# A change to a kernel

A Trainium2 kernel in Tile. Each change is traced through the code before it is run; then its result is given, and at the end why.

## The inputs

From the reference program:

~~~python
D_MODEL = 1024
BATCH = 1
SEQ = 512
DEPTH = 1
DEC_BATCH = 1
DEC_SEQ = 256
PAST_LEN = 128
D_MIX = D_MODEL
D_RG = D_MIX // 2
D_ML = D_MIX - D_RG
RG_BLOCKS = 8
RG_BW = D_RG // RG_BLOCKS
RG_C = 8.0
RG_CONV = 4
ML_HEADS = 4
ML_HD = D_ML // ML_HEADS
ML_CHUNK = 128
D_FF = 3 * D_MODEL
FFN_CONV = 3
N_GATE = 4 * ML_HEADS
N_IN = 2 * D_RG + 4 * D_ML + N_GATE
SPLITS = [D_RG, 2 * D_RG, 2 * D_RG + D_ML, 2 * D_RG + 2 * D_ML, 2 * D_RG + 3 * D_ML, 2 * D_RG + 4 * D_ML]
EPS = 1e-6
kernel_name = "hybrid_rglru_mlstm_bidir_encoder"
_drawn_inputs = setup_inputs
def setup_inputs(seed: int = 0) -> dict:
    key = jax.random.key(seed)
    ks = jax.random.split(key, 24)
    nrm = jax.random.normal
    f_base = jnp.linspace(3.0, 6.0, ML_HEADS)
    u = jax.random.uniform(ks[11], (DEPTH, 2, D_RG), minval=0.9, maxval=0.999)
    pa = u ** (1.0 / RG_C)
    return {
        "x_prompt": nrm(ks[0], (BATCH, SEQ, D_MODEL), jnp.float32),
        "x_sample": nrm(ks[1], (DEC_BATCH, DEC_SEQ, D_MODEL), jnp.float32),
        "norm1_g": 1.0 + 0.02 * nrm(ks[2], (DEPTH, D_MODEL)),
        "w_in": nrm(ks[3], (DEPTH, D_MODEL, N_IN)) * D_MODEL ** -0.5,
        "b_gates": 0.1 * nrm(ks[4], (DEPTH, 4, ML_HEADS)) + jnp.array([0.0, 1.0, 0.0, 1.0])[:, None] * f_base[None, :],
        "rg_conv_w": nrm(ks[5], (DEPTH, RG_CONV, D_RG)) * RG_CONV ** -0.5,
        "rg_conv_b": 0.01 * nrm(ks[6], (DEPTH, D_RG)),
        "rg_wa": nrm(ks[7], (DEPTH, 2, RG_BLOCKS, RG_BW, RG_BW)) * RG_BW ** -0.5,
        "rg_ba": 0.01 * nrm(ks[8], (DEPTH, 2, D_RG)),
        "rg_wx": nrm(ks[9], (DEPTH, 2, RG_BLOCKS, RG_BW, RG_BW)) * RG_BW ** -0.5,
        "rg_bx": 0.01 * nrm(ks[10], (DEPTH, 2, D_RG)),
        "rg_lambda": jnp.log(pa) - jnp.log1p(-pa),
        "ml_norm_g": 1.0 + 0.02 * nrm(ks[12], (DEPTH, D_ML)),
        "w_out": nrm(ks[13], (DEPTH, D_MIX, D_MODEL)) * D_MIX ** -0.5,
        "norm2_g": 1.0 + 0.02 * nrm(ks[14], (DEPTH, D_MODEL)),
        "w_up": nrm(ks[15], (DEPTH, D_MODEL, 2 * D_FF)) * D_MODEL ** -0.5,
        "ffn_conv_w": nrm(ks[16], (DEPTH, FFN_CONV, 2 * D_FF)) * FFN_CONV ** -0.5,
        "ffn_conv_b": 0.01 * nrm(ks[17], (DEPTH, 2 * D_FF)),
        "w_down": nrm(ks[18], (DEPTH, D_FF, D_MODEL)) * D_FF ** -0.5,
        "final_g": 1.0 + 0.02 * nrm(ks[19], (D_MODEL,)),
    }
def setup_inputs(seed=0):
    import zlib
    import numpy as np
    out = dict(_drawn_inputs(seed))
    spreads = {}
    factors = {'rg_ba': 64.0,
     'rg_bx': 64.0,
     'ml_norm_g': 7.636,
     'norm2_g': 4.007,
     'ffn_conv_b': 8.0,
     'final_g': 8.033,
     'rg_conv_b': 3.073}
    for name, (base, spread) in spreads.items():
        noise = np.random.default_rng([zlib.crc32(name.encode()), seed]).standard_normal(out[name].shape)
        drawn = base * np.exp(spread * noise) if base else spread * noise
        out[name] = __import__('jax').numpy.asarray(drawn.astype(out[name].dtype))
    for name, factor in factors.items():
        out[name] = (out[name] * factor).astype(out[name].dtype)
    return out
~~~

## The kernel

This version passes the check below. Parts that the changes do not touch are left out, as marked.

~~~python
from contextlib import ExitStack
import concourse.bass as bass
import concourse.tile as tile
from concourse import mybir
from concourse._compat import with_exitstack
from concourse.masks import make_identity
F32 = mybir.dt.float32
F32R = mybir.dt.float32r
I32 = mybir.dt.int32
AF = mybir.ActivationFunctionType
ALU = mybir.AluOpType
MUL, ADD, SUB, MAX, MIN = ALU.mult, ALU.add, ALU.subtract, ALU.max, ALU.min
P = 128
D = 1024
T1, T2 = 512, 256
NT = (T1 + T2) // P
NP = T1 + T2
HV = ((0, T1), (T1, NP))
EPS = 1e-6
SEQS = ((0, 4), (4, 6))
BIG = 1.0e30
HT = NP // 2
PTOK = (0, 3, 1, 4, 2, 5)
TAIL = 4
RG_W = (7.0, 4.0, 16.0)
ML_W = (2.0, 2.5, 2.0, 2.5)
LOOK = 2
@with_exitstack
def kernel_body(
    ctx: ExitStack,
    tc: tile.TileContext,
    x_tok: bass.AP,
    x_T: bass.AP,
    w_fm: bass.AP,
    w_first: bass.AP,
    w_tm: bass.AP,
    w_o: bass.AP,
    w_rg: bass.AP,
    w_out: bass.AP,
    w_up: bass.AP,
    w_down: bass.AP,
    g1: bass.AP,
    cols: bass.AP,
    b_gates: bass.AP,
    ml_g: bass.AP,
    g2: bass.AP,
    fin_g: bass.AP,
    out: bass.AP,
):
    nc = tc.nc
    V, A, G, PE = nc.vector, nc.scalar, nc.gpsimd, nc.tensor
    cst = ctx.enter_context(tc.tile_pool(name="cst", bufs=1))
    wpool = ctx.enter_context(tc.tile_pool(name="wpool", bufs=14))
    gran = ctx.enter_context(tc.tile_pool(name="gran", bufs=7))
    tiny = ctx.enter_context(tc.tile_pool(name="tiny", bufs=4))
    psb = ctx.enter_context(tc.tile_pool(name="psb", bufs=2, space=bass.MemoryType.PSUM))
    pss = ctx.enter_context(tc.tile_pool(name="pss", bufs=4, space=bass.MemoryType.PSUM))
    dram = ctx.enter_context(tc.tile_pool(name="dram", bufs=1, space=bass.MemoryType.DRAM))
    ctx.enter_context(tc.manual_schedule(engines={mybir.EngineType.PE, mybir.EngineType.SP}))
    def big_ps():
        return psb.tile([P, 1024], F32, tag="big", name="big")
    def sm_ps():
        return pss.tile([P, 512], F32, tag="sm", name="sm")
    def granule(name):
        return gran.tile([P, 4, NP], F32, tag="g", name=name)
    def r32(ap):
        return ap.bitcast(F32R)
    def wtile(name):
        return wpool.tile([P, 1056], F32, tag="u", name=name)
    def rawtile(name):
        return wpool.tile([P, 1056], F32, tag="raw", name=name, bufs=3)
    units = {}
    order = []
    def plan(key, src, n):
        order.append((key, src, n))
    issued = [0]
    def issue_to(i):
        while issued[0] < min(i, len(order)):
            key, src, n = order[issued[0]]
            issued[0] += 1
            if n is None:
                units[key] = src()
                continue
            raw = rawtile("w_raw")
            nc.sync.dma_start(raw[:, 0:n], src)
            if key[0] == "gw":
                t = wtile("w_gw")
                hi, lo = t[:, 0:n], t[:, 528 : 528 + n]
            else:
                hi, lo = wtile("w_hi")[:, 0:n], wtile("w_lo")[:, 0:n]
            A.activation(r32(hi), raw[:, 0:n], AF.Copy)
            G.tensor_tensor(r32(lo), raw[:, 0:n], hi, op=SUB)
            units[key] = (r32(hi), r32(lo))
    def unit(*key, look=LOOK):
        i = [o[0] for o in order].index(key)
        issue_to(i + 1 + look)
        return units.pop(key)
    plan(("v", 0, 0), w_tm[0, 0], 1056)
    plan(("v", 0, 1), w_tm[0, 1], 1056)
    plan(("gw", 0), w_rg[0], 512)
    plan(("gw", 1), w_rg[1], 512)
# ... lines 102 to 112 left out
    def up_set(j):
        g, v = rawtile("w_g"), rawtile("w_v")
        nc.sync.dma_start(g[:, 0:1024], w_up[j])
        nc.sync.dma_start(v[:, 0:1024], w_up[24 + j])
        a11, a12 = g[:, 0:512], g[:, 512:1024]
        a21, a22 = v[:, 0:512], v[:, 512:1024]
        st = wpool.tile([P, 1536], F32, tag="S", name="w_S", bufs=1)
        s2, s4, s3 = (st[:, 512 * i : 512 * i + 512] for i in range(3))
        gh, gl = wtile("w_gh"), wtile("w_gl")
        A.activation(r32(gh[:, 0:1024]), g[:, 0:1024], AF.Copy)
        G.tensor_tensor(r32(gl[:, 0:1024]), g[:, 0:1024], gh[:, 0:1024], op=SUB)
        V.tensor_tensor(s3, a11, a21, op=SUB)
        G.tensor_tensor(a21, a21, a22, op=ADD)
        V.tensor_tensor(s2, a21, a11, op=SUB)
        V.tensor_tensor(s4, a12, s2, op=SUB)
        sh, sl = wtile("w_sh"), wtile("w_sl")
        A.activation(r32(sh[:, 0:1024]), st[:, 0:1024], AF.Copy)
        G.tensor_tensor(r32(sl[:, 0:1024]), st[:, 0:1024], sh[:, 0:1024], op=SUB)
        vh, vl = wtile("w_vh"), wtile("w_vl")
        A.activation(r32(vh[:, 0:1024]), v[:, 0:1024], AF.Copy)
        G.tensor_tensor(r32(vl[:, 0:1024]), v[:, 0:1024], vh[:, 0:1024], op=SUB)
        s3t = wtile("w_s3")
        A.activation(r32(s3t[:, 0:512]), s3, AF.Copy)
        G.tensor_tensor(r32(s3t[:, 528:1040]), s3, s3t[:, 0:512], op=SUB)
        def half(h, l, i):
            return r32(h[:, 512 * i : 512 * i + 512]), r32(l[:, 512 * i : 512 * i + 512])
        return {1: half(gh, gl, 0), 2: half(gh, gl, 1), 6: half(sh, sl, 0), 3: half(sh, sl, 1),
                5: half(vh, vl, 0), 4: half(vh, vl, 1), 7: (r32(s3t[:, 0:512]), r32(s3t[:, 528:1040]))}
    for j in range(24):
        plan(("up", j), (lambda j=j: up_set(j)), None)
    for h in range(2):
        for k in range(24):
            plan(("down", h, k), w_down[k], 1024)
    def fm_mms(ps, wh, wl, xh, xl, first, last, halves=(0, 1)):
        seq = [(wh, xh), (wh, xl), (wl, xh)]
        for i, (w, x) in enumerate(seq):
            for hf in halves:
                lo, hi = HV[hf]
                dst = ps[hf][:, 0 : hi - lo] if isinstance(ps, tuple) else ps[:, lo:hi]
                PE.matmul(
                    dst,
                    lhsT=w,
                    rhs=x[:, lo:hi],
                    start=first and i == 0,
                    stop=last and i == 2,
                )
    g1c = cst.tile([P, 8], F32, name="g1c")
    nc.scalar.dma_start(g1c[:], g1)
    ones = cst.tile([P, P], F32, name="ones")
    V.memset(ones[:], 1.0)
    warm = sm_ps()
    for _ in range(8):
        PE.matmul(warm[:, 0:P], lhsT=ones[:], rhs=ones[:], start=True, stop=True)
    pre = cst.tile([P, 1], F32, name="pre")
    A.activation(pre[:], ones[:, 0:1], AF.Copy)
    x0, w0 = wtile("xraw"), rawtile("wraw")
    nc.sync.dma_start(x0[:, 0:T1], x_T[0, :, 0:T1])
    nc.sync.dma_start(w0[:, 0:P], w_first[0, :, 0:P])
    nc.sync.dma_start(x0[:, T1:NP], x_T[0, :, T1:NP])
    nc.sync.dma_start(w0[:, P:384], w_first[0, :, P:384])
    col = cst.tile([P, cols.shape[1]], F32, name="col")
    names = [("cw", 16), ("cb", 4), ("ba", 8), ("bx", 8), ("lam", 8), ("fw", 144), ("fb", 48)]
    off, cs = 0, {}
    for nm, n in names:
        cs[nm] = col[:, off : off + n]
        off += n
    bg = cst.tile([P, 16], F32, name="bg")
    ident = cst.tile([P, P], F32, name="ident")
    make_identity(nc, ident[:])
    tri, msk = [], []
    for d in range(2):
        sgn = 1 if d == 0 else -1
        t = cst.tile([P, P], F32, name=f"tri{d}")
        G.memset(t[:], 1.0)
        G.affine_select(t[:], t[:], pattern=[[sgn, P]], compare_op=ALU.is_ge, fill=0.0,
                        base=0, channel_multiplier=-sgn)
        tri.append(t)
        m = cst.tile([P, P], F32, name=f"msk{d}")
        G.memset(m[:], 0.0)
        G.affine_select(m[:], m[:], pattern=[[sgn, P]], compare_op=ALU.is_ge, fill=BIG,
                        base=0, channel_multiplier=-sgn)
        msk.append(m)
    def rsqrt(ss, n, inv, out_tile):
        x = tiny.tile([P, n], F32, tag="nx", name="nx")
        V.tensor_scalar(x[:], ss, inv, EPS, op0=MUL, op1=ADD)
        y = out_tile
        V.tensor_scalar(y.bitcast(I32), x[:].bitcast(I32), -0.5, float(0x5F3759DF), op0=MUL, op1=ADD)
        for _ in range(3):
            t = tiny.tile([P, n], F32, tag="nt", name="nt")
            V.tensor_tensor(t[:], y, y, op=MUL)
            V.scalar_tensor_tensor(t[:], t[:], -0.5, x[:], op0=MUL, op1=MUL)
            V.scalar_tensor_tensor(y, t[:], 1.5, y, op0=ADD, op1=MUL)
    def log1pexp_nabs(f, n):
        na = tiny.tile([P, n], F32, tag=f"l0{n}", name="na", bufs=1)
        V.tensor_scalar(na[:], f, -1.0, None, op0=MUL)
        V.tensor_tensor(na[:], na[:], f, op=MIN)
        y = tiny.tile([P, n], F32, tag=f"l1{n}", name="ly", bufs=1)
        A.activation(y[:], na[:], AF.Exp)
        w = tiny.tile([P, n], F32, tag=f"l2{n}", name="lw", bufs=1)
# ... lines 212 to 214 left out
        s = tiny.tile([P, n], F32, tag=f"l3{n}", name="ls", bufs=1)
# ... lines 216 to 225 left out
    def XH(k):
        return r32(xgh[k // 4][:, k % 4, :])
    def XL(k):
        return r32(xgl[k // 4][:, k % 4, :])
    ps3 = [big_ps(), big_ps(), (sm_ps(), sm_ps())]
    for k in range(8):
        if k:
            raww, raw = rawtile("wraw"), wtile("xraw")
            nc.sync.dma_start(raww[:, 0:384], w_first[k])
            nc.sync.dma_start(raw[:, 0:NP], x_T[k])
            if k == 2:
                nc.sync.dma_start(col[:], cols)
                nc.sync.dma_start(bg[:], b_gates.to_broadcast([P, 16]))
        else:
            raww, raw = w0, x0
        gk = g1c[:, k : k + 1]
        whl = wtile("whl")
        whi, wlo = whl[:, 0:384], whl[:, 512:896]
        xcuts, wcuts = (HV, ((0, P), (P, 384))) if k == 0 else (((0, NP),), ((0, 384),))
        for (a, b), (c, d) in zip(xcuts, wcuts):
            A.activation(XH(k)[:, a:b], raw[:, a:b], AF.Copy, scale=gk)
            if k:
                A.activation(r32(whi[:, c:d]), raww[:, c:d], AF.Copy)
            else:
                V.tensor_copy(r32(whi[:, c:d]), raww[:, c:d])
            V.scalar_tensor_tensor(XL(k)[:, a:b], raw[:, a:b], gk, xgh[k // 4][:, k % 4, a:b], op0=MUL, op1=SUB)
            G.tensor_tensor(r32(wlo[:, c:d]), raww[:, c:d], whi[:, c:d], op=SUB)
        A.activation(raw[:, 0:NP], raw[:, 0:NP], AF.Square)
        if k:
            V.tensor_tensor(x0[:, 0:NP], x0[:, 0:NP], raw[:, 0:NP], op=ADD)
        for m in range(3):
            if k == 7 and m == 1:
                sps = sm_ps()
                for t in range(NT):
                    PE.matmul(sps[:, t : t + 1], lhsT=x0[:, t * P : (t + 1) * P], rhs=ones[:, 0:1],
                              start=True, stop=True)
            w_ = [r32(t[:, m * P : (m + 1) * P]) for t in (whi, wlo)]
            fm_mms(ps3[m], *w_, XH(k), XL(k), k == 0, k == 7)
    issue_to(2)
    c4 = cst.tile([P, 8], F32, name="c4")
    c4m2 = cst.tile([P, 8], F32, name="c4m2")
    hba = cst.tile([P, 16], F32, name="hba")
    def rg_consts():
        L = log1pexp_nabs(cs["lam"], 8)
        V.tensor_scalar(c4[:], cs["lam"], -1.0, 0.0, op0=MUL, op1=MAX)
        V.tensor_tensor(c4[:], c4[:], L[:], op=ADD)
        V.tensor_scalar(c4m2[:], c4[:], -4.0, None, op0=MUL)
        V.tensor_scalar(c4[:], c4[:], 2.0, None, op0=MUL)
        V.tensor_scalar(hba[:, 0:8], cs["ba"], 0.5, None, op0=MUL)
        V.tensor_scalar(hba[:, 8:16], cs["bx"], 0.5, None, op0=MUL)
    rstd = cst.tile([P, NT], F32, name="rstd")
    rsqrt(sps[:, 0:NT], NT, 1.0 / D, rstd[:])
    rg_consts()
    rstdh = cst.tile([P, NT], F32, name="rstdh")
    V.tensor_scalar(rstdh[:], rstd[:], 0.5, None, op0=MUL)
    R = cst.tile([P, NP], F32, name="R")
# ... lines 282 to 285 left out
        live = True
# ... lines 287 to 302 left out
        for _ in f_stream:
            pass
    def fm_tile(m):
        hi, lo = unit("fm", m)
        ps = big_ps()
        for k in range(8):
            fm_mms(ps, hi[:, k * P : (k + 1) * P], lo[:, k * P : (k + 1) * P], XH(k), XL(k), k == 0, k == 7)
            if k < 7:
                yield 0.98
        return ps
    hs = granule("hs")
    rgstack = ExitStack()
    rgp = rgstack.enter_context(tc.tile_pool(name="rgp", bufs=11))
    def rtile(name):
        return rgp.tile([P, NP], F32, tag="rt", name=name)
    def parts(ps):
        if isinstance(ps, tuple):
            return tuple((lo, hi, p[:, 0 : hi - lo]) for (lo, hi), p in zip(HV, ps))
        return ((0, NP, ps[:, 0:NP]),)
    def rg_evac(i, ps):
        for lo, hi, p in parts(ps):
            V.tensor_tensor(hs[:, i, lo:hi], p, R[:, lo:hi], op=MUL)
    def rg_front(i):
        xs = hs[:, i, :]
# ... lines 327 to 340 left out
        hi, lo = gw
# ... lines 342 to 379 left out
    def rg_stream():
# ... lines 381 to 395 left out
        for i in range(4):
            xc, xh, xl = nxt
            gw = unit("gw", i)
            t2 = rgp.tile([P, 2, NP], F32, tag="t2", name="t2", bufs=2)
# ... lines 400 to 417 left out
    gt = cst.tile([P, NT, 16], F32, name="gt")
# ... lines 419 to 437 left out
    def dch(t, d):
        return t[:, 32 * d : 32 * d + 24].rearrange("p (c h) -> p c h", h=4)
    LF = cst.tile([P, 64], F32, name="LF")
    LI = cst.tile([P, 64], F32, name="LI")
    Bc = cst.tile([P, 64], F32, name="Bc")
    Ac = cst.tile([P, 64], F32, name="Ac")
    row = cst.tile([1, 64 * 4], F32, name="row")
    ML, DR, MP, BL = (row[:, 64 * i : 64 * i + 64] for i in range(4))
    AT = cst.tile([64, P], F32, name="AT")
    am = cst.tile([64, 1], F32, name="am")
    DEC = cst.tile([P, 64], F32, name="DEC")
    WG = cst.tile([P, 64], F32, name="WG")
    mcol = cst.tile([64, 1], F32, name="mcol")
    CM = cst.tile([64, P], F32, name="CM")
    WI = cst.tile([64, P], F32, name="WI")
    EM = cst.tile([P, 64], F32, name="EM")
    md = dram.tile([64, P], F32, name="md")
    wd = dram.tile([64, P], F32, name="wd")
    def rv(t, d, cl):
        t = dch(t, d)
        if len(cl) == 1:
            return t[:, cl[0], :]
        return t[:, cl[0] : cl[1] + 1 : cl[1] - cl[0], :]
    def gate_stream():
# ... lines 462 to 467 left out
        L = log1pexp_nabs(LF[:], 64)
# ... lines 469 to 499 left out
        V.tensor_tensor(DR, MP, ML, op=SUB)
# ... lines 501 to 521 left out
    mlp = {}
    mlstack = ExitStack()
    def stile(name):
        return mlp["p"].tile([P, 516], F32, tag="s", name=name)
    def hv(t):
        return t[:, 0:512].rearrange("p (h e) -> p h e", h=4)
    def ktok(c):
        if c in kts:
            return kts.pop(c)
        ps = sm_ps()
        for h in range(4):
            PE.transpose(ps[:, h * P : (h + 1) * P], kT[:, h, c * P : c * P + P], ident[:])
        kt = stile("ktok")
        A.activation(kt[:, 0:512], ps[:], AF.Copy)
        return kt
    def pair_ps(c, d):
        if d == 0 and c < 3:
            return sm_ps(), sm_ps(), None
        t = big_ps()
        return t[:, 0:512], t[:, 512:1024], t[:]
    def vweight(c, d):
        q0 = 32 * d + 4 * c
        vw = stile("vw")
        vwv = vw[:, 0:516].rearrange("p (h e) -> p h e", h=4)
        wg = WG[:, q0 : q0 + 4].rearrange("p (h o) -> p h o", o=1)
        G.tensor_tensor(vwv, v[c], wg.to_broadcast([P, 4, P + 1]), op=MUL)
        return vwv
# ... lines 549 to 574 left out
        G.tensor_tensor(hv(m), hv(m), mk.to_broadcast([P, 4, P]), op=ADD)
# ... lines 576 to 583 left out
    def scores(c, ms):
        sp = sm_ps()
        p0 = c * P
        for h in range(4):
            PE.matmul(sp[:, h * P : (h + 1) * P], lhsT=kT[:, h, p0 : p0 + P], rhs=qT[:, h, p0 : p0 + P],
                      start=True, stop=True)
        for m in ms:
            V.tensor_tensor(m[:, 0:512], m[:, 0:512], sp[:], op=MUL)
    def head_out(c, d, m, wq, C, hc):
        q0 = 32 * d + 4 * c
        nps = pair_ps(c, 0)
        for h in range(4):
            o = (h % 2) * (P + 1)
            PE.matmul(nps[h // 2][:, o : o + P + 1], lhsT=m[:, h * P : (h + 1) * P], rhs=v[c][:, h, :],
                      start=True, stop=C is None)
            if C is not None:
                PE.matmul(nps[h // 2][:, o : o + P + 1], lhsT=wq[:, h * P : (h + 1) * P],
                          rhs=C[:, h * 129 : h * 129 + 129], start=False, stop=True)
        rd = tiny.tile([P, 4], F32, tag="rd", name="rd")
        if nps[2] is None:
            nv = [nps[b][:, 0:258].rearrange("p (j e) -> p j e", j=2) for b in range(2)]
            for b in range(2):
                den = nv[b][:, :, P]
                V.tensor_tensor(rd[:, 2 * b : 2 * b + 2], den, EM[:, q0 + 2 * b : q0 + 2 * b + 2], op=MAX)
                V.scalar_tensor_tensor(rd[:, 2 * b : 2 * b + 2], den, -1.0, rd[:, 2 * b : 2 * b + 2], op0=MUL, op1=MAX)
        else:
            nv4 = nps[2].rearrange("p (b e) -> p b e", b=2)[:, :, 0:258].rearrange("p b (j e) -> p b j e", j=2)
            nv = [nv4[:, b] for b in range(2)]
# ... lines 612 to 617 left out
        for h in range(4):
            b, j = divmod(h, 2)
            dst = hc[:, h * P : (h + 1) * P]
            if d == 0:
                V.tensor_scalar(dst, nv[b][:, j, 0:P], rd[:, h : h + 1], None, op0=MUL)
            else:
                V.scalar_tensor_tensor(dst, nv[b][:, j, 0:P], rd[:, h : h + 1], dst, op0=MUL, op1=ADD)
    def head_norm(hc):
        mlg = mlp["g"]
        ssh = tiny.tile([P, 4], F32, tag="ssh", name="ssh")
        for h in range(4):
            j_ = tiny.tile([P, P], F32, tag="junk", name="junk", bufs=1)
            A.activation(j_[:], hc[:, h * P : (h + 1) * P], AF.Square, accum_out=ssh[:, h : h + 1])
        rs = tiny.tile([P, 4], F32, tag="rs", name="rs")
        rsqrt(ssh[:], 4, 1.0 / P, rs[:])
        for h in range(4):
            V.scalar_tensor_tensor(hc[:, h * P : (h + 1) * P], hc[:, h * P : (h + 1) * P], rs[:, h : h + 1],
                                   mlg[:, h * P : (h + 1) * P], op0=MUL, op1=MUL)
    def ml_stream():
        yield "rg"
        mlp["p"] = mlstack.enter_context(tc.tile_pool(name="ml", bufs=22))
        mlg = stile("mlg")
        mlp["g"] = mlg
        nc.scalar.dma_start(mlg[:, 0:512], ml_g.to_broadcast([P, 512]))
        V.tensor_scalar(mlg[:, 0:512], mlg[:, 0:512], 0.5, None, op0=MUL)
        yield "k"
        for s0, s1 in SEQS:
            C = None
            for c in range(s1 - 1, s0, -1):
# ... lines 647 to 651 left out
                C = state_step(c, 1, kt, vwv, C)
# ... lines 653 to 655 left out
        def prepare(c):
            upd = c not in (3, 5)
            return [weights_of(c, 0), weights_of(c, 1)], (vweight(c, 0) if upd else None)
        nxt = prepare(0)
        yield 1.0
# ... lines 661 to 664 left out
        for c in range(NT):
            if c in (0, 4):
                Cf = None
            cur, vwv = nxt
            hc = stile("h")
            if c + 1 < NT:
                nxt = prepare(c + 1)
            yield ML_W[2]
            head_out(c, 0, *cur[0], Cf, hc)
            yield ML_W[0]
            if vwv is not None:
                Cf = state_step(c, 0, kt, vwv, Cf)
            yield ML_W[1]
            head_out(c, 1, *cur[1], Cb.get(c), hc)
            if c + 1 < NT:
                if nxt[1] is not None:
                    kt = ktok(c + 1)
                scores(c + 1, [nxt[0][0][0], nxt[0][1][0]])
            head_norm(hc)
            hml.append(hc)
            done.add(f"h{c}")
            yield ML_W[3]
    def o_tile(c, j, us, tail):
        p0 = c * P
        ps = sm_ps()
        terms = [(k, i) for k in range(8) for i in range(3)]
        if tail:
            terms = [(k, 1) for k in range(8)] + [(k, i) for k in range(8) for i in (0, 2)]
        for n, (k, i) in enumerate(terms):
            hi, lo = us[k // 4]
            w = lo if i == 2 else hi
            x = XL(k) if i == 1 else XH(k)
            o = (k % 4) * 256
            PE.matmul(ps[:, 0:256], lhsT=x[:, p0 : p0 + P], rhs=w[:, o : o + 256], start=n == 0, stop=n == 23)
            if n == 11:
                yield 1.32
        ot = stile("ot")
        A.activation(ot[:, 0:256], ps[:, 0:256], AF.Tanh, scale=rstdh[:, c : c + 1])
        opend.append((c, j, ot))
        yield 1.32
    opend = []
    def fill_stream():
        yield from v_group(0)
        ps = yield from fm_tile(3)
# ... lines 709 to 725 left out
        for i in range(0, 4, 2):
            gg = []
            for j in range(2):
                ps = yield from fm_tile(12 + i + j)
                t = wtile("gg")
                V.tensor_tensor(t[:, 0:NP], ps[:, 0:NP], R[:], op=MUL)
                gg.append(t)
                yield 0.98
            for j in range(2):
                A.activation(gg[j][:, 0:NP], gg[j][:, 0:NP], AF.Gelu_apprx_tanh)
                V.tensor_tensor(hs[:, i + j, :], hs[:, i + j, :], gg[j][:, 0:NP], op=MUL)
        for j in range(2):
            us = [unit("o", 2 * j + i) for i in range(2)]
            for c in range(NT):
                while len(opend) >= 4:
                    yield None
                yield from o_tile(c, j, us, j == 1 and c == NT - 1)
    def main_stream():
        yield from rg_stream()
        yield from gate_stream()
        yield from ml_stream()
    def apply_ready():
        for e in list(opend):
            c, j, ot = e
            if f"h{c}" in done:
                dst = hml[c][:, 256 * j : 256 * j + 256]
                V.scalar_tensor_tensor(dst, ot[:, 0:256], 1.0, dst, op0=ADD, op1=MUL)
                opend.remove(e)
    def fill_with_apply():
        for cost in fill_stream():
            apply_ready()
            yield cost
# ... lines 758 to 760 left out
    for i in range(4):
        A.activation(r32(mh0[:, i, :]), hs[:, i, :], AF.Copy)
        V.tensor_tensor(r32(ml0[:, i, :]), hs[:, i, :], mh0[:, i, :], op=SUB)
    x2 = [[None, None] for _ in range(NT)]
    def evac(c, hf, ps):
        if x2[c][hf] is None:
            x2[c][hf] = stile("x2")
            nc.sync.dma_start(x2[c][hf][:, 0:512], x_tok[c, :, hf * 512 : hf * 512 + 512])
        xx = x2[c][hf][:, 0:512]
        V.tensor_tensor(xx, ps[:, 0:512], xx, op=ADD)
        return xx
    def tm_mms(ps, acts, units, hf, first=True, last=True):
        n = len(units)
        for k in range(n):
            (ah, al), (wh, wl) = acts[k], units[k]
            for i, (a, w) in enumerate(((ah, wh), (al, wh), (ah, wl))):
                PE.matmul(ps[:, 0:512], lhsT=a, rhs=w[:, hf * 512 : hf * 512 + 512],
                          start=first and k == 0 and i == 0, stop=last and k == n - 1 and i == 2)
    def square(c, i, xx, n):
        if i == 0:
            sums[c] = tiny.tile([P, 4], F32, tag="s2", name="s2")
        j_ = stile("sq")
        A.activation(j_[:, 0:n], xx, AF.Square, accum_out=sums[c][:, i : i + 1])
    sums = {}
    def tok_rstd(c):
        s2 = sums.pop(c)
        pre = tiny.tile([P, 3], F32, tag="pre", name="pre")
        V.tensor_scalar(pre[:, 0:1], s2[:, 0:1], 1.0 / D, EPS, op0=MUL, op1=ADD)
        last = s2[:, 1:2]
        rt = tiny.tile([P, 3], F32, tag="rt", name="rt")
        A.activation(rt[:, 0:1], last, AF.Sqrt, bias=pre[:, 0:1], scale=1.0 / D)
        V.tensor_scalar(pre[:, 2:3], last, 1.0 / D, pre[:, 0:1], op0=MUL, op1=ADD)
        V.tensor_scalar(pre[:, 2:3], pre[:, 2:3], -0.5, None, op0=MUL)
        V.reciprocal(rt[:, 1:2], rt[:, 0:1])
        V.scalar_tensor_tensor(rt[:, 2:3], rt[:, 1:2], rt[:, 1:2], pre[:, 2:3], op0=MUL, op1=MUL)
        V.scalar_tensor_tensor(rt[:, 0:1], rt[:, 2:3], 1.5, rt[:, 1:2], op0=ADD, op1=MUL)
        return rt[:, 0:1]
    for n in range(2):
        us = [unit("out", 2 * n + i) for i in range(2)]
        for c in range(NT):
            p0 = c * P
            acts = [(r32(mh0[:, 2 * n + i, p0 : p0 + P]), r32(ml0[:, 2 * n + i, p0 : p0 + P])) for i in range(2)]
            for hf in range(2):
                ps = sm_ps()
                tm_mms(ps, acts, us, hf)
                evac(c, hf, ps)
    x2d = dram.tile([NT, P, D], F32, name="x2d")
    HQ = {i: granule(f"hq{i}") for i in (1, 5, 3, 2, 7, 6, 4)}
    def quad(x):
        return x[:, 0:512].rearrange("p (k t) -> p k t", k=4)
    def put(i, o, x, eng):
        hi, lo = HQ[i][:, :, o : o + P], HQ[i][:, :, HT + o : HT + o + P]
        A.activation(r32(hi), quad(x), AF.Copy)
        eng.tensor_tensor(r32(lo), quad(x), hi, op=SUB)
    def mix_T(c):
        ps = sm_ps()
        for h in range(4):
            PE.transpose(ps[:, h * P : (h + 1) * P], hml[c][:, h * P : (h + 1) * P], ident[:])
        th, tl = stile("mth"), stile("mtl")
        A.activation(r32(th[:, 0:512]), ps[:], AF.Copy)
        V.tensor_tensor(r32(tl[:, 0:512]), ps[:], th[:, 0:512], op=SUB)
        return th, tl
    gb = rawtile("g2b")
    nc.sync.dma_start(gb[:, 0:D], g2.to_broadcast([P, D]))
    def norm2_front(c):
        rr = tok_rstd(c)
        xs = []
        for hf in range(2):
            xn = stile("xn")
            V.scalar_tensor_tensor(xn[:, 0:512], x2[c][hf][:, 0:512], rr, gb[:, hf * 512 : hf * 512 + 512],
                                   op0=MUL, op1=MUL)
            nc.sync.dma_start(x2d[c, :, hf * 512 : hf * 512 + 512], x2[c][hf][:, 0:512])
            xs.append(xn)
        return xs
    xq = {}
    def norm2_back(c, xs):
        got = []
        for hf in range(2):
            ps = sm_ps()
            for h in range(4):
                PE.transpose(ps[:, h * P : (h + 1) * P], xs[hf][:, h * P : (h + 1) * P], ident[:])
            x = stile("xq")
            if hf:
                V.tensor_copy(x[:, 0:512], ps[:])
            else:
                A.activation(x[:, 0:512], ps[:], AF.Copy)
            got.append(x)
        if c < 3:
            xq[c] = got
            put(1, c * P, got[0], G)
            put(2, c * P, got[1], G)
            return
        o = (c - 3) * P
        x11, x21 = xq.pop(c - 3)
        x12, x22 = got
        t = [stile("tq") for _ in range(4)]
        t1, t2, t3, t4 = (x[:, 0:512] for x in t)
        V.tensor_tensor(t1, x12[:, 0:512], x11[:, 0:512], op=SUB)
        put(5, o, t[0], V)
        V.tensor_tensor(t2, x22[:, 0:512], t1, op=SUB)
        put(6, o, t[1], V)
        G.tensor_tensor(t3, x22[:, 0:512], x12[:, 0:512], op=SUB)
        put(7, o, t[2], G)
        V.tensor_tensor(t4, x21[:, 0:512], t2, op=SUB)
        put(3, o, x22, G)
        put(4, o, t[3], V)
    us = [unit("out", 4 + i, look=1) for i in range(4)]
    mt = {PTOK[0]: mix_T(PTOK[0])}
    fr = {}
    for n, c in enumerate(PTOK):
        if n + 1 < NT:
            mt[PTOK[n + 1]] = mix_T(PTOK[n + 1])
        th, tl = mt.pop(c)
        acts = [(r32(th[:, i * P : i * P + P]), r32(tl[:, i * P : i * P + P])) for i in range(4)]
        for hf in range(2):
            ps = sm_ps()
            tm_mms(ps, acts, us, hf)
            square(c, hf, evac(c, hf, ps), 512)
        fr[c] = norm2_front(c)
        if n:
            norm2_back(PTOK[n - 1], fr.pop(PTOK[n - 1]))
    def prod(bank, w, i, first, a=0, b=HT):
        hq = HQ[i]
        seq = [(k, j) for k in range(4) for j in range(3)]
        for n, (k, j) in enumerate(seq):
            wt = w[i][1 if j == 2 else 0][:, k * P : k * P + P]
            off = HT if j == 1 else 0
            PE.matmul(bank[:, a:b], lhsT=wt, rhs=r32(hq[:, k, off + a : off + b]),
                      start=first and n == 0, stop=n == len(seq) - 1, skip_group_check=True)
    actd = dram.tile([24, P, NP], F32, name="actd")
    ffs = ExitStack()
    ffp = None
    def etile(name):
        return ffp.tile([P, HT], F32, tag="e", name=name)
    def vtile(name):
        return ffp.tile([P, NP], F32, tag="v", name=name, bufs=7)
    def banks(j):
        if j % 2 == 0:
            t = [big_ps(), big_ps()]
            return [t[i // 2][:, 512 * (i % 2) : 512 * (i % 2) + HT] for i in range(4)]
        return [sm_ps()[:, 0:HT] for _ in range(4)]
    def conv(x, m):
        fw, fb = cs["fw"], cs["fb"]
        t = vtile("cv")
        A.activation(t[:], x[:], AF.Identity, bias=fb[:, m : m + 1], scale=fw[:, 48 + m : 49 + m])
        for lo, hi in HV:
            V.scalar_tensor_tensor(t[:, lo + 1 : hi], x[:, lo : hi - 1], fw[:, m : m + 1], t[:, lo + 1 : hi],
                                   op0=MUL, op1=ADD)
            V.scalar_tensor_tensor(t[:, lo : hi - 1], x[:, lo + 1 : hi], fw[:, 96 + m : 97 + m], t[:, lo : hi - 1],
                                   op0=MUL, op1=ADD)
        return t
    spill = []
    def up_block(j, w, bk, begun=()):
        ba, bb, bc, bd = bk
        p1, q, wv = etile("p1"), etile("q"), etile("wv")
        gt_, vl_ = vtile("gt"), vtile("vl")
        def run(bank, i, first):
            if i not in begun:
                prod(bank, w, i, first)
        run(ba, 1, True)
        A.activation(p1[:], ba, AF.Copy)
        run(bd, 7, True)
        run(bb, 6, True)
        V.tensor_tensor(q[:], bb, p1[:], op=ADD)
        V.tensor_tensor(wv[:], bd, q[:], op=ADD)
        run(bc, 5, True)
        V.tensor_tensor(vl_[:, HT:NP], bc, wv[:], op=ADD)
        prod(ba, w, 2, False)
        A.activation(gt_[:, 0:HT], ba, AF.Copy)
        prod(bd, w, 4, False)
        V.tensor_tensor(vl_[:, 0:HT], bd, q[:], op=ADD)
        prod(bc, w, 3, False)
        V.tensor_tensor(gt_[:, HT:NP], bc, q[:], op=ADD)
        cv = conv(vl_, 24 + j)
        cg = conv(gt_, j)
        A.activation(cg[:], cg[:], AF.Gelu_apprx_tanh)
        V.tensor_tensor(cg[:], cg[:], cv[:], op=MUL)
        if spill:
            spill.pop()()
        spill.append(lambda: nc.sync.dma_start(actd[j], cg[:]))
    w0 = unit("up", 0, look=0)
    bk0 = banks(0)
    early = list(zip((0, 1, 2, 3), (1, 6, 5, 7)))
    for b, i in early:
        prod(bk0[b], w0, i, True, 0, 2 * P)
    norm2_back(PTOK[-1], fr.pop(PTOK[-1]))
    for b, i in early:
        prod(bk0[b], w0, i, False, 2 * P, HT)
    mlstack.close()
    ffp = ffs.enter_context(tc.tile_pool(name="ffp", bufs=7, reuse_waits="tile"))
    for j in range(24):
        w = unit("up", j, look=1) if j else w0
        if j == 0:
            issue_to([o[0] for o in order].index(("up", 1)) + 1)
        up_block(j, w, banks(j) if j else bk0, (1, 5, 6, 7) if j == 0 else ())
    spill.pop()()
    ffs.close()
    dp = ctx.enter_context(tc.tile_pool(name="dp", bufs=6, reuse_waits="tile"))
    mlp["p"] = dp
    fgb = rawtile("fgb")
    nc.sync.dma_start(fgb[:, 0:D], fin_g.to_broadcast([P, D]))
    def final(c, ps):
        z = None
        for hf in range(2):
            xx = x2[c][hf][:, 0:512]
            V.tensor_tensor(xx, ps[hf], xx, op=ADD)
            square(c, hf, xx, 512)
            if hf == 0:
                z = stile("z")[:, 0:512]
                G.tensor_tensor(z, xx, fgb[:, 0:512], op=MUL)
        rr = tok_rstd(c)
        V.scalar_tensor_tensor(xx, xx, rr, fgb[:, 512:1024], op0=MUL, op1=MUL)
        A.activation(z, z, AF.Copy, scale=rr)
        nc.scalar.dma_start(out[c, :, 0:512], z)
        nc.sync.dma_start(out[c, :, 512:1024], xx)
    def load_act(h, k):
        t = dp.tile([P, HT], F32, tag="ar", name="a_raw", bufs=5)
        nc.sync.dma_start(t[:], actd[k, :, h * HT : h * HT + HT])
        ah = dp.tile([P, HT], F32, tag="ah", name="a_hi", bufs=6)
        al = dp.tile([P, HT], F32, tag="al", name="a_lo", bufs=6)
        A.activation(r32(ah[:]), t[:], AF.Copy)
        V.tensor_tensor(r32(al[:]), t[:], ah[:], op=SUB)
        return ah, al
    acts = {}
    aorder = [(h, k) for h in range(2) for k in range(24)]
    def act(h, k):
        i = aorder.index((h, k))
        for key in aorder[i : i + 4]:
            if key not in acts and key[0] * 24 + key[1] > act.top:
                acts[key] = load_act(*key)
                act.top = key[0] * 24 + key[1]
        return acts.pop((h, k))
    act.top = -1
    for h in range(2):
        xr = granule("xr")[:].rearrange("p a b -> p (a b)")
        for c in range(3):
            for hf in range(2):
                x2[3 * h + c][hf] = xr[:, 1024 * c + 512 * hf : 1024 * c + 512 * hf + 512]
        bk = []
        for c in range(3):
            if c == (2 if h == 0 else 0):
                bk.append((sm_ps()[:, 0:512], sm_ps()[:, 0:512]))
            else:
                t = big_ps()
                bk.append((t[:, 0:512], t[:, 512:1024]))
        def mms(a, u, c, hf, k):
            (ah, al), (wh, wl) = a, u
            for i, (x, w) in enumerate(((ah, wh), (al, wh), (ah, wl))):
                PE.matmul(bk[c][hf], lhsT=r32(x[:, c * P : c * P + P]), rhs=w[:, hf * 512 : hf * 512 + 512],
                          start=k == 0 and i == 0, stop=k == 23 and i == 2)
        for k in range(24 - TAIL):
            a = act(h, k)
            u = unit("down", h, k)
            for c in range(3):
                for hf in range(2):
                    mms(a, u, c, hf, k)
            if k == 12:
                for c in range(3):
                    for hf in range(2):
                        nc.sync.dma_start(x2[3 * h + c][hf][:, 0:512], x2d[3 * h + c, :, hf * 512 : hf * 512 + 512])
        rest = [(act(h, k), unit("down", h, k), k) for k in range(24 - TAIL, 24)]
        for c in range(3):
            for hf in range(2):
                for a, u, k in rest:
                    mms(a, u, c, hf, k)
            final(3 * h + c, bk[c])
def _pack(inputs):
    import numpy as np
    g = {k: np.asarray(v) for k, v in inputs.items()}
    x = np.concatenate([g["x_prompt"].reshape(T1, D), g["x_sample"].reshape(T2, D)], 0)
    def fm(w):
        n = w.shape[1] // P
        return w.reshape(8, P, n, P).transpose(2, 1, 0, 3).reshape(n, P, 8 * P)
    w_in = g["w_in"][0]
    rg, gate, q, k, v, o, gt = np.split(w_in, [512, 1024, 1536, 2048, 2560, 3072], axis=1)
    w_fm = fm(np.concatenate([rg, q, k, gate], 1))
    w_tm = np.zeros((2, 2, P, 4 * 264), w_in.dtype)
    for j in range(2):
        a = np.concatenate([v[:, 256 * j : 256 * j + 256], gt[:, 8 * j : 8 * j + 8]], 1)
        w_tm[j] = a.reshape(2, 4, P, 264).transpose(0, 2, 1, 3).reshape(2, P, 4 * 264)
    w_o = o.reshape(2, 4, P, 2, 256).transpose(3, 0, 2, 1, 4).reshape(4, P, 1024)
    wr = np.zeros((4, P, 2, 2, P), w_in.dtype)
    for j, nm in enumerate(("rg_wa", "rg_wx")):
        w = g[nm][0]
        for d in range(2):
            for b in range(8):
                i, s = divmod(b, 2)
                wr[i, 64 * s : 64 * s + 64, d, j, 64 * s : 64 * s + 64] = w[d, b]
    w_rg = wr.reshape(4, P, 512)
    def ch(a):
        return np.asarray(a).reshape(-1, P).T
    cols = np.concatenate(
        [ch(g["rg_conv_w"][0]), ch(g["rg_conv_b"][0]), ch(g["rg_ba"][0]), ch(g["rg_bx"][0]),
         ch(g["rg_lambda"][0]), ch(g["ffn_conv_w"][0]), ch(g["ffn_conv_b"][0])], 1)
    return {
        "x_tok": x.reshape(NT, P, D),
        "x_T": x.T.reshape(8, P, NP),
        "w_fm": w_fm,
        "w_first": np.ascontiguousarray(rg[:, 0:384]).reshape(8, P, 384),
        "w_tm": w_tm,
        "w_o": w_o,
        "w_rg": w_rg,
        "w_out": g["w_out"][0].reshape(8, P, D),
        "w_up": fm(g["w_up"][0]),
        "w_down": g["w_down"][0].reshape(24, P, D),
        "g1": ch(g["norm1_g"][0]),
        "cols": cols,
        "b_gates": g["b_gates"].reshape(1, 16),
        "ml_g": g["ml_norm_g"].reshape(1, 512),
        "g2": g["norm2_g"].reshape(1, D),
        "fin_g": g["final_g"].reshape(1, D),
    }
def kernel(**inputs):
# ... lines 1074 to 1077 left out
    from concourse.bass_utils import run_bass_kernel_spmd as _run
    nc = _bacc.Bacc("TRN2", target_bir_lowering=False, num_devices=1,
                     dynamic_dma_scratch_size=1024)
    arrays, args = {}, []
    for name, a in _pack(inputs).items():
        a = _np.ascontiguousarray(a)
        arrays[f"in_{name}_dram"] = a
        args.append(nc.dram_tensor(f"in_{name}_dram", a.shape, _mybir.dt.from_np(a.dtype), kind="ExternalInput").ap())
    args.append(nc.dram_tensor("out_0_dram", (NT, P, D), F32, kind="ExternalOutput").ap())
# ... lines 1087 to 1092 left out
~~~

## The check

Each version is built for the chip and then run in the instruction-level simulator with its race detector on. The run must end, and the outputs must be finite and agree with the reference within bounds. A version can fail by a data race, a semaphore race, a deadlock, NaN or inf, wrong values, a read of memory that it has not written, or a refusal by the build. The simulator fills memory that was never written with NaN and refuses most reads of bytes that still belong to an earlier tile. Tile gives a tile its slot at its first write; tiles of one tag take their slots in the order in which the code first writes them, while other ready work may be reordered; a deadlock over slots is found when the kernel is built. The race detector takes semaphore waits and drains, with what follows from them, as order. Queue order serves between TensorE's matmuls and transposes, except in the row-tile case below; on another engine it does not order a compute instruction's write after an earlier compute instruction's read, whatever the distance. It also counts as data races, when nothing orders them, two engines on one PSUM bank and 32-partition quadrant, reads included; two matmuls from different row tiles of one tiling mode into one bank and quadrant; and two Pool instructions in which different Q7 cores both read or both write the same 16 partitions, the cores being counted from each operand's start partition. A wait on an engine's compute instruction covers its earlier compute instructions. Most reads of SBUF or PSUM bytes last written under another tensor's name are refused, padding included.

## Change 1, to the kernel above

~~~diff
--- before.py
+++ after.py
@@ -53,8 +53,9 @@
     wpool = ctx.enter_context(tc.tile_pool(name="wpool", bufs=14))
     gran = ctx.enter_context(tc.tile_pool(name="gran", bufs=7))
     tiny = ctx.enter_context(tc.tile_pool(name="tiny", bufs=4))
-    psb = ctx.enter_context(tc.tile_pool(name="psb", bufs=2, space=bass.MemoryType.PSUM))
-    pss = ctx.enter_context(tc.tile_pool(name="pss", bufs=4, space=bass.MemoryType.PSUM))
+    pstack = ExitStack()
+    psb = pstack.enter_context(tc.tile_pool(name="psb", bufs=2, space=bass.MemoryType.PSUM))
+    pss = pstack.enter_context(tc.tile_pool(name="pss", bufs=4, space=bass.MemoryType.PSUM))
     dram = ctx.enter_context(tc.tile_pool(name="dram", bufs=1, space=bass.MemoryType.DRAM))
     ctx.enter_context(tc.manual_schedule(engines={mybir.EngineType.PE, mybir.EngineType.SP}))
     def big_ps():
@@ -89,7 +90,7 @@
             else:
                 hi, lo = wtile("w_hi")[:, 0:n], wtile("w_lo")[:, 0:n]
             A.activation(r32(hi), raw[:, 0:n], AF.Copy)
-            G.tensor_tensor(r32(lo), raw[:, 0:n], hi, op=SUB)
+            (V if key[0] == "down" else G).tensor_tensor(r32(lo), raw[:, 0:n], hi, op=SUB)
             units[key] = (r32(hi), r32(lo))
     def unit(*key, look=LOOK):
         i = [o[0] for o in order].index(key)
@@ -776,10 +777,9 @@
             for i, (a, w) in enumerate(((ah, wh), (al, wh), (ah, wl))):
                 PE.matmul(ps[:, 0:512], lhsT=a, rhs=w[:, hf * 512 : hf * 512 + 512],
                           start=first and k == 0 and i == 0, stop=last and k == n - 1 and i == 2)
-    def square(c, i, xx, n):
+    def square(c, i, xx, n, j_):
         if i == 0:
             sums[c] = tiny.tile([P, 4], F32, tag="s2", name="s2")
-        j_ = stile("sq")
         A.activation(j_[:, 0:n], xx, AF.Square, accum_out=sums[c][:, i : i + 1])
     sums = {}
     def tok_rstd(c):
@@ -833,10 +833,10 @@
             xs.append(xn)
         return xs
     xq = {}
-    def norm2_back(c, xs):
+    def norm2_back(c, xs, new_ps=sm_ps):
         got = []
         for hf in range(2):
-            ps = sm_ps()
+            ps = new_ps()
             for h in range(4):
                 PE.transpose(ps[:, h * P : (h + 1) * P], xs[hf][:, h * P : (h + 1) * P], ident[:])
             x = stile("xq")
@@ -875,7 +875,7 @@
         for hf in range(2):
             ps = sm_ps()
             tm_mms(ps, acts, us, hf)
-            square(c, hf, evac(c, hf, ps), 512)
+            square(c, hf, evac(c, hf, ps), 512, stile("sq"))
         fr[c] = norm2_front(c)
         if n:
             norm2_back(PTOK[n - 1], fr.pop(PTOK[n - 1]))
@@ -892,38 +892,38 @@
     ffp = None
     def etile(name):
         return ffp.tile([P, HT], F32, tag="e", name=name)
-    def vtile(name):
-        return ffp.tile([P, NP], F32, tag="v", name=name, bufs=7)
-    def banks(j):
-        if j % 2 == 0:
-            t = [big_ps(), big_ps()]
-            return [t[i // 2][:, 512 * (i % 2) : 512 * (i % 2) + HT] for i in range(4)]
-        return [sm_ps()[:, 0:HT] for _ in range(4)]
-    def conv(x, m):
+    def vtile(name, bufs=5):
+        return ffp.tile([P, NP], F32, tag="v", name=name, bufs=bufs)
+    pstack.close()
+    ps8 = ctx.enter_context(tc.tile_pool(name="ps8", bufs=5, space=bass.MemoryType.PSUM, reuse_waits="tile"))
+    def bank():
+        return ps8.tile([P, 512], F32, tag="b", name="b")
+    def conv(x, m, lo, hi):
         fw, fb = cs["fw"], cs["fb"]
-        t = vtile("cv")
-        A.activation(t[:], x[:], AF.Identity, bias=fb[:, m : m + 1], scale=fw[:, 48 + m : 49 + m])
-        for lo, hi in HV:
-            V.scalar_tensor_tensor(t[:, lo + 1 : hi], x[:, lo : hi - 1], fw[:, m : m + 1], t[:, lo + 1 : hi],
-                                   op0=MUL, op1=ADD)
-            V.scalar_tensor_tensor(t[:, lo : hi - 1], x[:, lo + 1 : hi], fw[:, 96 + m : 97 + m], t[:, lo : hi - 1],
-                                   op0=MUL, op1=ADD)
-        return t
+        t, n = ps8.tile([P, 512], F32, tag="c", name="cv", bufs=3), hi - lo
+        A.activation(t[:, 0:n], x[:, lo:hi], AF.Identity, bias=fb[:, m : m + 1], scale=fw[:, 48 + m : 49 + m])
+        V.scalar_tensor_tensor(t[:, 1:n], x[:, lo : hi - 1], fw[:, m : m + 1], t[:, 1:n], op0=MUL, op1=ADD)
+        V.scalar_tensor_tensor(t[:, 0 : n - 1], x[:, lo + 1 : hi], fw[:, 96 + m : 97 + m], t[:, 0 : n - 1],
+                               op0=MUL, op1=ADD)
+        return t[:, 0:n]
     spill = []
-    def up_block(j, w, bk, begun=()):
-        ba, bb, bc, bd = bk
+    def up_block(j, w, begun=None):
+        begun = begun or {}
         p1, q, wv = etile("p1"), etile("q"), etile("wv")
         gt_, vl_ = vtile("gt"), vtile("vl")
-        def run(bank, i, first):
-            if i not in begun:
-                prod(bank, w, i, first)
-        run(ba, 1, True)
+        def run(i):
+            if i in begun:
+                return begun[i][:, 0:HT]
+            t = bank()[:, 0:HT]
+            prod(t, w, i, True)
+            return t
+        ba = run(1)
         A.activation(p1[:], ba, AF.Copy)
-        run(bd, 7, True)
-        run(bb, 6, True)
+        bd = run(7)
+        bb = run(6)
         V.tensor_tensor(q[:], bb, p1[:], op=ADD)
         V.tensor_tensor(wv[:], bd, q[:], op=ADD)
-        run(bc, 5, True)
+        bc = run(5)
         V.tensor_tensor(vl_[:, HT:NP], bc, wv[:], op=ADD)
         prod(ba, w, 2, False)
         A.activation(gt_[:, 0:HT], ba, AF.Copy)
@@ -931,32 +931,50 @@
         V.tensor_tensor(vl_[:, 0:HT], bd, q[:], op=ADD)
         prod(bc, w, 3, False)
         V.tensor_tensor(gt_[:, HT:NP], bc, q[:], op=ADD)
-        cv = conv(vl_, 24 + j)
-        cg = conv(gt_, j)
-        A.activation(cg[:], cg[:], AF.Gelu_apprx_tanh)
-        V.tensor_tensor(cg[:], cg[:], cv[:], op=MUL)
+        cg, a_ = vtile("cg"), vtile("a")
+        for lo, hi in HV:
+            tg = conv(gt_, j, lo, hi)
+            A.activation(cg[:, lo:hi], tg, AF.Gelu_apprx_tanh)
+            tv = conv(vl_, 24 + j, lo, hi)
+            V.tensor_tensor(a_[:, lo:hi], tv, cg[:, lo:hi], op=MUL)
         if spill:
-            spill.pop()()
-        spill.append(lambda: nc.sync.dma_start(actd[j], cg[:]))
+            spill.pop()(nc.sync)
+        spill.append(lambda eng: eng.dma_start(actd[j], a_[:]))
     w0 = unit("up", 0, look=0)
-    bk0 = banks(0)
-    early = list(zip((0, 1, 2, 3), (1, 6, 5, 7)))
-    for b, i in early:
-        prod(bk0[b], w0, i, True, 0, 2 * P)
-    norm2_back(PTOK[-1], fr.pop(PTOK[-1]))
-    for b, i in early:
-        prod(bk0[b], w0, i, False, 2 * P, HT)
+    bk0 = {i: bank() for i in (1, 6, 5, 7)}
+    for i in (1, 6, 5, 7):
+        prod(bk0[i], w0, i, True, 0, 2 * P)
+    norm2_back(PTOK[-1], fr.pop(PTOK[-1]), lambda: ps8.tile([P, 512], F32, tag="c", name="tr", bufs=3))
+    for i in (1, 6, 5, 7):
+        prod(bk0[i], w0, i, False, 2 * P, HT)
     mlstack.close()
-    ffp = ffs.enter_context(tc.tile_pool(name="ffp", bufs=7, reuse_waits="tile"))
+    ffp = ffs.enter_context(tc.tile_pool(name="ffp", bufs=6, reuse_waits="tile"))
+    def load_act(h, k):
+        t = ffp.tile([P, HT], F32, tag="ar", name="a_raw", bufs=4)
+        nc.sync.dma_start(t[:], actd[k, :, h * HT : h * HT + HT])
+        ah = ffp.tile([P, HT], F32, tag="ah", name="a_hi", bufs=6)
+        al = ffp.tile([P, HT], F32, tag="al", name="a_lo", bufs=6)
+        A.activation(r32(ah[:]), t[:], AF.Copy)
+        V.tensor_tensor(r32(al[:]), t[:], ah[:], op=SUB)
+        return ah, al
+    acts = {}
+    aorder = [(h, k) for h in range(2) for k in range(24)]
+    atop = [0]
+    def act_to(i):
+        while atop[0] < min(i, 48):
+            acts[aorder[atop[0]]] = load_act(*aorder[atop[0]])
+            atop[0] += 1
+    def act(h, k):
+        act_to(aorder.index((h, k)) + 3)
+        return acts.pop((h, k))
     for j in range(24):
-        w = unit("up", j, look=1) if j else w0
+        w = unit("up", j, look=1 if j < 23 else 0) if j else w0
         if j == 0:
             issue_to([o[0] for o in order].index(("up", 1)) + 1)
-        up_block(j, w, banks(j) if j else bk0, (1, 5, 6, 7) if j == 0 else ())
-    spill.pop()()
-    ffs.close()
-    dp = ctx.enter_context(tc.tile_pool(name="dp", bufs=6, reuse_waits="tile"))
-    mlp["p"] = dp
+        up_block(j, w, bk0 if j == 0 else None)
+    act_to(3)
+    issue_to([o[0] for o in order].index(("down", 0, 2)))
+    spill.pop()(nc.scalar)
     fgb = rawtile("fgb")
     nc.sync.dma_start(fgb[:, 0:D], fin_g.to_broadcast([P, D]))
     def final(c, ps):
@@ -964,45 +982,25 @@
         for hf in range(2):
             xx = x2[c][hf][:, 0:512]
             V.tensor_tensor(xx, ps[hf], xx, op=ADD)
-            square(c, hf, xx, 512)
+            square(c, hf, xx, 512, vtile("sq"))
             if hf == 0:
-                z = stile("z")[:, 0:512]
+                z = vtile("z")[:, 0:512]
                 G.tensor_tensor(z, xx, fgb[:, 0:512], op=MUL)
         rr = tok_rstd(c)
         V.scalar_tensor_tensor(xx, xx, rr, fgb[:, 512:1024], op0=MUL, op1=MUL)
         A.activation(z, z, AF.Copy, scale=rr)
         nc.scalar.dma_start(out[c, :, 0:512], z)
         nc.sync.dma_start(out[c, :, 512:1024], xx)
-    def load_act(h, k):
-        t = dp.tile([P, HT], F32, tag="ar", name="a_raw", bufs=5)
-        nc.sync.dma_start(t[:], actd[k, :, h * HT : h * HT + HT])
-        ah = dp.tile([P, HT], F32, tag="ah", name="a_hi", bufs=6)
-        al = dp.tile([P, HT], F32, tag="al", name="a_lo", bufs=6)
-        A.activation(r32(ah[:]), t[:], AF.Copy)
-        V.tensor_tensor(r32(al[:]), t[:], ah[:], op=SUB)
-        return ah, al
-    acts = {}
-    aorder = [(h, k) for h in range(2) for k in range(24)]
-    def act(h, k):
-        i = aorder.index((h, k))
-        for key in aorder[i : i + 4]:
-            if key not in acts and key[0] * 24 + key[1] > act.top:
-                acts[key] = load_act(*key)
-                act.top = key[0] * 24 + key[1]
-        return acts.pop((h, k))
-    act.top = -1
+    nb = [0]
+    def down_bank():
+        nb[0] += 1
+        return ps8.tile([P, 512], F32, tag="b" if nb[0] % 8 < 5 else "c", name="d", bufs=5 if nb[0] % 8 < 5 else 3)
     for h in range(2):
         xr = granule("xr")[:].rearrange("p a b -> p (a b)")
         for c in range(3):
             for hf in range(2):
                 x2[3 * h + c][hf] = xr[:, 1024 * c + 512 * hf : 1024 * c + 512 * hf + 512]
-        bk = []
-        for c in range(3):
-            if c == (2 if h == 0 else 0):
-                bk.append((sm_ps()[:, 0:512], sm_ps()[:, 0:512]))
-            else:
-                t = big_ps()
-                bk.append((t[:, 0:512], t[:, 512:1024]))
+        bk = [[down_bank(), down_bank()] for _ in range(3)]
         def mms(a, u, c, hf, k):
             (ah, al), (wh, wl) = a, u
             for i, (x, w) in enumerate(((ah, wh), (al, wh), (ah, wl))):
@@ -1024,6 +1022,7 @@
                 for a, u, k in rest:
                     mms(a, u, c, hf, k)
             final(3 * h + c, bk[c])
+    ffs.close()
 def _pack(inputs):
     import numpy as np
     g = {k: np.asarray(v) for k, v in inputs.items()}
~~~

### Trace

1. The diff, hunk by hunk.
 - PSUM pools `psb` (2 x 2 banks) and `pss` (4 banks) move from `ctx` to `pstack`.
 - The lo part of "down" units moves from G to V.
 - `square` takes its scratch `j_` as an argument; `norm2_back` takes `new_ps`.
 - `banks` goes. `pstack.close()` is followed by `ps8`: tag "b" with 5 bufs, tag "c" with 3.
 - `conv` works on one half of `HV` and writes a PSUM "c" tile.
 - `up_block` takes its banks one by one, and adds `cg` and `a_` (tag "v", 5 slots). The spill takes an engine.
 - The early products use "b" tiles and the last `norm2_back` uses "c" tiles.
 - `ffp` now holds e 6, v 5, ar 4, ah 6, al 6 and lives to the end; `dp` goes.
 - Look-ahead over activations is two pairs beyond the current one. The first loads and down units are issued before the last spill, which leaves on the scalar queue.
 - `final` uses `vtile`; `down_bank` deals out "b" and "c".

2. PSUM space. Old: 2 x 4 KiB + 4 x 2 KiB = 16 KiB. New: 5 + 3 tiles of 512 fp32 = 8 banks = 16 KiB, which the Trainium skill's PSUM page gives as the whole of it per partition. It fits only because `pstack.close()` comes first. Is an old helper called after that? `sm_ps` and `big_ps` stay in `mix_T`, `norm2_back`, the stream code and the out loops, all run earlier; the one later `norm2_back` gets the lambda on "c". The later banks come from `bank`, `conv` and `down_bank`. No stale call remains.

3. SBUF space. `ffp`: e 6 x 1536 = 9216; v 5 x 3072 = 15360; ar 4 x 1536 = 6144; ah and al 2 x 9216 = 18432. Sum 49152. The earlier `rgp` held at least 11 x 3072 + 2 x 6144 = 46080, and `ml` 22 x 2064 = 45408 (45760 padded), so the peak may grow by about 3 KiB.
 - wpool: 14 x 4224 + 3 x 4224 + 6144 = 77952. gran: 7 x 12288 = 86016.
 - Printed `cst` tiles, padded to 32 bytes: 12224. Printed `tiny` tags: eight of 4 x 32 = 1024, junk 512, l0 to l3 for n = 8 and 64: 1152; together 2688.
 - Fixed part 178880; with `ffp` 228032. 224 KiB is 229376; less the 1024 of `dynamic_dma_scratch_size`, 228352.
 So at most 320 bytes remain on the printed tiles. Lines left out may hold further small constants, so the total cannot be closed fully; the printed part fits.

4. Early products. `prod(bk0[i], w0, i, True, 0, 2 * P)` starts the group on columns 0:256, then `False` on 256:384. Does the second add onto stale data? The start clears the bits of the whole 2 KiB bank, as the PSUM page states, so columns 256:384 have clear bits and are overwritten at the first matmul, then accumulated. Four "b" tiles are four separate banks, so no start clears another group. The dict `{1, 6, 5, 7}` matches `run(1)`, `run(7)`, `run(6)`, `run(5)`. The additions of 2, 4 and 3 go to ba, bd, bc with `False`, as the algebra needs.

5. "b" slots in the loop. Block 0 holds four. Block 1: `run(1)` takes the fifth; `run(7)` needs one released, and bb of block 0 is released by `V.tensor_tensor(q[:], bb, ...)`, which needs only PE work already queued. In block 12 the same: all readers of a block's banks are A and V ops whose inputs are earlier products. PE never waits for something behind itself.

6. `conv` in PSUM. Operand legality: activation writes fp32 to PSUM; each tap reads `x` in SBUF and `t` in PSUM, one PSUM tensor input, with an fp32 output. The product reads `tv` in PSUM and `cg` in SBUF. Is anything on G? No. Unwritten bytes: `t[:, 0:n]` is written by the activation before the taps; for the second half n = 256 and only 0:256 is returned. The halves are 0:512 and 512:768, and taps stay inside, so the sequence edges match the old loop. A bank clash would need two engines in one tile; each "c" tile is one bank and its accesses are a RAW chain: activation, two taps, then gelu or product.

7. "c" slots. Order tg0, tv0, tg1, tv1 against three slots: tg0 is freed by its gelu, tv0 by its product, so tv1 waits on tg0 only. Block 0 starts after the two "tr" tiles, which are freed by an A copy and a V copy. No circle.

8. "v" slots. First writes per block: vl, gt, cg, a_. At a_ of block j the live tiles are at most a_(j-1), vl, gt, cg and a_: exactly five. Does a release hang on something behind it? a_(j-1) leaves by `spill.pop()(nc.sync)`, placed after a_(j) in the text, but its DMA waits only for a_(j-1). At vl of block j+1 a slot comes from a_(j-1), whose DMA is on SP before the weights `up_set(j+2)`. In front of it on SP stand only the raw loads of `up_set(j+1)`, whose raw slots are freed by weight splits that need u slots from PE block j-2. No dependence returns to a_(j-1). The closure binds `a_` and `j` per call.

9. End of the up phase. `unit("up", 22, look=1)` issues up 23, and `look=0` at 23 issues nothing more. Then `act_to(3)` loads actd 0 to 2, written by spills 0 to 2 long before in the text. `issue_to` gives down 0,0 and 0,1. The store of actd[23] on scalar follows; is its later read ordered? It is loaded when k reaches 21, after the store in the text, so the tracked dependence on `actd` carries a wait across the queues. fgb takes one of three raw slots; two remain for down units.

10. Activation slots. At k = 23 `act_to(26)` has loaded 24 and 25 while `rest` holds 20 to 23: six ah and six al, equal to 6 bufs. The next load, 26, comes with `act(1, 0)`, after the `rest` matmuls. Units at that point: 20 to 23 plus (1,0) and (1,1), 12 of 14 u slots. Neither count overruns.

11. `down_bank`. Counts 1 to 4 give b, 5 and 6 give c; 7 gives c, 8 (8 % 8 = 0) to 12 give b. Half 1 takes the third c, the fifth b, then four b freed by `final(0)` and `final(1)`. PE finished those matmuls, and V reads them in `final`. Products and `start=k == 0 and i == 0` have one bank per (c, hf).

12. `final` and scratch. sq, z, sq use "v" slots; `square` writes `j_[:, 0:512]` of 768 and nothing reads it. z is written on G from SBUF operands. No `stile` call follows `mlstack.close()`. The V split of down units writes f32r as V does in `load_act`.

13. Forecast. The riskiest new access is the PSUM convolution tile shared between A and V; the chain in each one-bank tile closes it. The tightest point is space, at most 320 bytes spare on printed tiles, with unseen constants an open term. No step reached a failure, so a pass is expected, with a space refusal as the main alternative.

Verdict before the run: it passes the check (chance of passing: 81 in 100).

### Result

The version passed the check. It also gave the right result on a Trainium2 chip.

## Why change 1 passed

A near version deadlocked:

~~~text
DeadlockException: Deadlock detected!
Tile a_hi_8024 (needed by I-8026, InstActivation from kernel.py::957) is waiting for a slot of tag 'ah' of pool 'ffp' (bufs=3); all of that tag's slots are held by a_hi_7952, a_hi_7982, a_hi_8012.
If the tiles on a line above must be live at the same time, raise bufs= for their tag or give some of them another tag.
  line 1086, in kernel: with _tile.TileContext(nc) as tc:
~~~

From that version to this one:

~~~diff
--- before.py
+++ after.py
@@ -951,8 +951,8 @@
     ffp = ffs.enter_context(tc.tile_pool(name="ffp", bufs=6, reuse_waits="tile"))
     def load_act(h, k):
-        t = ffp.tile([P, HT], F32, tag="ar", name="a_raw", bufs=5)
+        t = ffp.tile([P, HT], F32, tag="ar", name="a_raw", bufs=4)
         nc.sync.dma_start(t[:], actd[k, :, h * HT : h * HT + HT])
-        ah = ffp.tile([P, HT], F32, tag="ah", name="a_hi", bufs=3)
-        al = ffp.tile([P, HT], F32, tag="al", name="a_lo", bufs=3)
+        ah = ffp.tile([P, HT], F32, tag="ah", name="a_hi", bufs=6)
+        al = ffp.tile([P, HT], F32, tag="al", name="a_lo", bufs=6)
         A.activation(r32(ah[:]), t[:], AF.Copy)
         V.tensor_tensor(r32(al[:]), t[:], ah[:], op=SUB)
~~~

The tightest place is the end of a half. `rest = [(act(h, k), unit("down", h, k), k) for k in range(24 - TAIL, 24)]` takes four activation pairs. Then every (c, hf) uses all four before the next, so k = 20 is last read at c = 2, hf = 1, while k = 23 is already needed at c = 0, hf = 0. PE order is fixed by `manual_schedule`, so four pairs must be live at once.

`bufs=6` on "ah" and "al" covers those four plus the two that `act_to(... + 3)` loads beyond k = 23.

With `bufs=3` the message shows a_hi_8024 waiting while three tiles hold all slots of "ah". The ids step by 30, 30, then 12. The step of 12 fits 18 matmuls (six calls of three) missing between two loads, as inside `rest`; so likely k = 20, 21, 22 hold and k = 23 waits. The message does not name the k. k = 23 needs a release of k = 20, which comes only after PE has used k = 23.

The rule comes from the message and the code: tiles that must be live together need as many slots. The earlier kernel had the same `rest`, protected by `bufs=6` in `dp`. A count of four or five was not run.

The trace in hindsight. Step 10 decided it: six pairs against `bufs=6`, and 12 of 14 u slots, both right on a recount.

Step 8 is right too in "need u slots from PE block j-2". `up_set` takes seven u tiles (gh, gl, sh, sl, vh, vl, s3t), so 14 slots hold two sets. With three raw slots and two raw tiles per set, the raw loads of set j+1 wait for splits of sets j-1 and j, and set j reuses the u slots of set j-2, freed by PE block j-2.

Step 3 left unseen constants open; the build accepted the space, so that doubt is settled. The on-chip run also gave right values with the PSUM convolution tiles of step 6.

To carry over. When a pool with look-ahead tiles is moved or resized, count the tiles that a batched tail such as `rest` keeps live until its last consumer, and check that each tag has at least that many slots.
